# A change to a kernel

A Trainium2 kernel in Tile. Each change is traced through the code before it is run; then its result is given, and at the end why.

## The inputs

From the reference program:

~~~python
D_MODEL = 2048
BATCH = 1
SEQ = 256
DEPTH = 1
CHUNK = 64
N_BRANCH = 4
BRANCH = 512
CONV_W = 3
GLA_HEADS = 4
GLA_DK = 64
GLA_DV = 128
GLA_KEY = GLA_HEADS * GLA_DK
GLA_LOW_RANK = 16
GLA_LOGIT_NORM = 16.0
DIFF_HEADS = 4
DIFF_D = 64
Q_BLOCK = 128
RWKV_HEADS = 8
RWKV_HD = 64
RWKV_DECAY_LORA = 96
RWKV_AAA_LORA = 96
RWKV_MV_LORA = 64
RWKV_GATE_LORA = 256
D_FF = -(-8 * D_MODEL // (3 * 256)) * 256
RMS_EPS = 1e-6
HEAD_EPS = 1e-5
RWKV_GN_EPS = 64e-5
NEG_INF = -1e30
CONV_SIZES = (BRANCH, BRANCH, BRANCH)
GLA_SIZES = (GLA_KEY, GLA_KEY, GLA_HEADS * GLA_DV, BRANCH, GLA_LOW_RANK)
DIFF_SIZES = (DIFF_HEADS * 2 * DIFF_D,) * 3
RWKV_SIZES = (BRANCH, BRANCH, BRANCH, RWKV_DECAY_LORA, RWKV_AAA_LORA, RWKV_GATE_LORA)
GATE_SIZE = N_BRANCH * D_MODEL
TOP_SIZES = (sum(CONV_SIZES), sum(GLA_SIZES), sum(DIFF_SIZES), sum(RWKV_SIZES), GATE_SIZE)
N_IN = sum(TOP_SIZES)
kernel_name = 'hybrid_chunk_causal_gated_merge'
_first_inputs = setup_inputs
~~~

The reference program's inputs, by name, type and shape:

~~~text
x: float32 [1, 256, 2048]
norm_mix_pre: float32 [1, 2048]
w_in: float32 [1, 2048, 14800]
conv_w: float32 [1, 3, 512]
gla_wa2: float32 [1, 16, 256]
gla_ba: float32 [1, 256]
gla_norm: float32 [1, 128]
diff_lq1: float32 [1, 64]
diff_lk1: float32 [1, 64]
diff_lq2: float32 [1, 64]
diff_lk2: float32 [1, 64]
diff_norm: float32 [1, 128]
rw_mu: float32 [1, 1984]
rw_w0: float32 [1, 512]
rw_w2: float32 [1, 96, 512]
rw_a0: float32 [1, 512]
rw_a2: float32 [1, 96, 512]
rw_g2: float32 [1, 256, 512]
rw_kk: float32 [1, 512]
rw_ka: float32 [1, 512]
rw_rk: float32 [1, 512]
rw_lnw: float32 [1, 512]
rw_lnb: float32 [1, 512]
rw_v0: float32 [0, 512]
rw_v1: float32 [0, 512, 64]
rw_v2: float32 [0, 64, 512]
w_branch: float32 [1, 4, 512, 2048]
w_out: float32 [1, 2048, 2048]
norm_mix_post: float32 [1, 2048]
norm_ffn_pre: float32 [1, 2048]
w_gate: float32 [1, 2048, 5632]
w_up: float32 [1, 2048, 5632]
w_down: float32 [1, 5632, 2048]
norm_ffn_post: float32 [1, 2048]
~~~

## The kernel

This version passes the check below. Parts that the changes do not touch are left out, as marked.

~~~python
import math
import numpy as np
import concourse.bass as bass
import concourse.tile as tile
from concourse import mybir
F32 = mybir.dt.float32
F32R = mybir.dt.float32r
I32 = mybir.dt.int32
AF = mybir.ActivationFunctionType
ALU = mybir.AluOpType
AX = mybir.AxisListType
PSUM = bass.MemoryType.PSUM
# ... lines 13 to 19 left out
CCOL = {}
# ... lines 21 to 23 left out
    CCOL[_k] = (_n, _w)
# ... lines 25 to 61 left out
def rwkv_mixer(e, Zr, Zk, Zv, Zl, wa, g2, out_hi, out_lo):
    tc, nc = e.tc, e.nc
    V, S, G, T = nc.vector, nc.scalar, nc.gpsimd, nc.tensor
    vec, ident = e.vec, e.ident
    def m4(name, shape=(128, 4, 256), dt=F32):
        return e.M.tile(list(shape), dt, tag="m4", name=name)
    def pair(name, shape):
        return [m4(name, shape) for _ in range(2)]
    def vc(k, i, p=128):
        o = VCOL[k][0] + i
        return vec[:p, o:o + 1]
# ... lines 73 to 76 left out
    for q, (n, Z) in enumerate((("l", Zl), ("k", Zk), ("r", Zr), ("v", Zv))):
        t = m4("zm_" + n)
        mo = {"r": 0, "k": 4, "v": 8, "l": 12}[n]
        if n == "l":
            parts = [(96, 0, 2), (128, 2, 4)]
        else:
            parts = [(128, 0, 4)]
        for p, a, b in parts:
            V.tensor_tensor(t[:p, a:b, :], Z[:p, a:b, 0:256], Z[:p, a:b, 1:257], op=ALU.subtract)
            for i in range(a, b):
                V.scalar_tensor_tensor(t[:p, i, :], t[:p, i, :], vc("mu", mo + i, p), Z[:p, i, 1:257],
                                       op0=ALU.mult, op1=ALU.add)
# ... lines 89 to 94 left out
    for ft in range(4):
        ps = e.ps()
        T.matmul(ps[:, 0:256], wa[:96, 0, ft * 128:(ft + 1) * 128], zl[:96, 0, :], start=True, stop=True)
        S.activation(LW[:, ft, :], ps[:, 0:256], AF.Tanh, bias=half[:, ft:ft + 1], scale=0.5)
    for ft in range(4):
        ps = e.ps()
        T.matmul(ps[:, 0:256], wa[:96, 1, ft * 128:(ft + 1) * 128], zl[:96, 1, :], start=True, stop=True)
        S.activation(A[:, ft, :], ps[:, 0:256], AF.Tanh, bias=half[:, 4 + ft:5 + ft], scale=0.5)
    for ft in range(4):
        ps = e.ps()
        for j in range(2):
            T.matmul(ps[:, 0:256], g2[:, j, ft * 128:(ft + 1) * 128], zl[:, 2 + j, :], start=j == 0, stop=j == 1)
        S.copy(Gt[:, ft, :], ps[:, 0:256])
    ch = 0.5 * math.exp(-0.5)
    V.tensor_scalar(LW, LW, -ch, -ch, op0=ALU.mult, op1=ALU.add)
    C = m4("C")
    for ft in range(4):
        V.tensor_tensor_scan(C[:, ft, :], e.reset, LW[:, ft, :], 0.0, op0=ALU.mult, op1=ALU.add)
    Pm = m4("Pm")
    G.tensor_tensor(Pm, C, LW, op=ALU.subtract)
# ... lines 115 to 118 left out
    S.activation(Pi, C, AF.Exp, scale=-1.0)
    Pc = e.M.tile([128, 4, 4], F32, tag="Pc", name="Pc")
    G.tensor_copy(Pc, P.rearrange("p f (c t) -> p f c t", t=64)[:, :, :, 63])
    KK = m4("KK")
    G.tensor_tensor(KK, zm["k"], vb("kk", 256), op=ALU.mult)
    sq = m4("sq")
    S.activation(sq, KK, AF.Square)
    ps = e.ps()
    rn = e.M.tile([128, 2, 8], F32, tag="rn", name="rn")
    for i in range(2):
        for ft in range(4):
            T.matmul(ps[:, i * 8:i * 8 + 8], sq[:, ft, i * 128:(i + 1) * 128], e.sel[:, ft, :], start=ft == 0, stop=ft == 3)
    V.tensor_scalar(rn, ps[:, 0:16].rearrange("p (i h) -> p i h", i=2), 1e-24, None, op0=ALU.max)
    G.tensor_tensor(rn, rn, e.mhalf.unsqueeze(2).to_broadcast([128, 2, 8]), op=ALU.pow)
# ... lines 133 to 135 left out
    for fp in range(2):
        ps = e.ps()
        pv = ps.rearrange("p (f t) -> p f t", f=2)
        for f in range(2):
            ft = 2 * fp + f
            for i in range(2):
                T.transpose(pv[:, f, i * 128:(i + 1) * 128], RR[:, i, ft * 128:(ft + 1) * 128], ident)
        V.tensor_tensor(KK[:, 2 * fp:2 * fp + 2, :], KK[:, 2 * fp:2 * fp + 2, :], pv, op=ALU.mult)
    KP = m4("KP")
    V.tensor_scalar(KP, A, 0.5, -0.5, op0=ALU.mult, op1=ALU.add)
    for ft in range(4):
        V.tensor_scalar(KP[:, ft, :], KP[:, ft, :], vc("ka", ft), 1.0, op0=ALU.mult, op1=ALU.add)
    V.tensor_tensor(KP, KP, zm["k"], op=ALU.mult)
    V.tensor_scalar(A, A, 0.5, 0.5, op0=ALU.mult, op1=ALU.add)
    V.tensor_tensor(A, A, KK, op=ALU.mult)
    RK = m4("RK")
    G.tensor_tensor(RK, zm["r"], KP, op=ALU.mult)
    G.tensor_tensor(RK, RK, vb("rk", 256), op=ALU.mult)
    BV = m4("BV")
    for fp in range(2):
        ps = e.ps()
# ... lines 157 to 160 left out
    for fp in range(2):
# ... lines 162 to 164 left out
        V.tensor_tensor(o3(KB, 0), v3(A), v3(Pi), op=ALU.mult)
        G.tensor_tensor(o3(KB, 1), v3(KP), v3(Pi), op=ALU.mult)
        G.tensor_tensor(o3(QA, 1), v3(zm["r"]), v3(P), op=ALU.mult)
# ... lines 168 to 172 left out
    for c in range(4):
        ps = e.ps()
        for ft in range(4):
            if c == 0:
                T.transpose(ps[0:64, ft * 128:(ft + 1) * 128], vz[:, ft, 0:64], ident)
            else:
                T.transpose(ps[:, ft * 128:(ft + 1) * 128], vz[:, ft, c * 64 - 64:c * 64 + 64], ident)
# ... lines 180 to 184 left out
    for c in range(4):
        t = m4("AM", (128, 4, 2, 128))
        for hh in range(2):
            ps = e.ps()
            sl = slice(64 * hh, 64 * hh + 64)
# ... lines 190 to 194 left out
    for c in range(4):
        ps = e.ps()
        for ft in range(4):
            T.transpose(ps[:, ft * 128:(ft + 1) * 128], kb(ft, c), ident)
# ... lines 199 to 208 left out
    G.memset(NN, 0.0)
    nf = NN.rearrange("p a b -> p (a b)")
    G.memset(nf[:, 0:1024:33], 1.0)
    for k in range(31, 0, -1):
        w = 32 - k
        G.tensor_tensor(tmp[:, 0:k, 0:w], D[:, 0:k, k:k + 1].to_broadcast([64, k, w]),
                        NN[:, k:k + 1, k:32].to_broadcast([64, k, w]), op=ALU.mult)
        G.tensor_tensor(NN[:, 0:k, k:32], NN[:, 0:k, k:32], tmp[:, 0:k, 0:w], op=ALU.add)
# ... lines 217 to 227 left out
    for hf in range(2):
        ms = slice(16 * hf, 16 * hf + 16)
        N = N2t[hf]
        G.memset(N[32:64, :, 0:32], 0.0)
        nc.gpsimd.dma_start(N[0:32, :, 0:32], nd[16 * hf:16 * hf + 16].rearrange("m s t -> s m t"))
        nc.gpsimd.dma_start(N[32:64, :, 32:64], nd[32 + 16 * hf:48 + 16 * hf].rearrange("m s t -> s m t"))
        Zt = m4("Zt", (32, 16, 32))
        ps = e.ps()
        for mm in range(16):
            m = hf * 16 + mm
            T.matmul(ps[0:32, mm * 32:(mm + 1) * 32], AM[m // 8][0:32, m % 8, 32:64], T1[:, m, :], start=True, stop=True)
        V.tensor_copy(Zt, ps[0:32].rearrange("p (m x) -> p m x", m=16))
        ps = e.ps()
        for mm in range(16):
            T.matmul(ps[0:32, mm * 32:(mm + 1) * 32], Zt[:, mm, :], N2[:, hf * 16 + mm, :], start=True, stop=True)
        V.tensor_copy(N[0:32, :, 32:64], ps[0:32].rearrange("p (m x) -> p m x", m=16))
    hp = e.tc.high_priority(offset=2 * e.boost)
    hp.__enter__()
    pf = [e.psl(), e.psl()]
    Sb = None
    for c in range(4):
# ... lines 249 to 256 left out
        X = e.M.tile([128, 8, 64], F32, tag="X", name="X", bufs=2)
        V.tensor_copy(X[0:64], p1[0:64].rearrange("p (h v) -> p h v", h=8))
        p2 = e.ps()
        for h in range(8):
            T.matmul(p2[0:64, h * 64:(h + 1) * 64], N2t[c // 2][:, (c % 2) * 8 + h, :], X[0:64, h, :], start=True, stop=True)
# ... lines 262 to 265 left out
        if c < 3:
# ... lines 267 to 270 left out
            MP = e.M.tile([128, 4, 128], F32, tag="MP", name="MP", bufs=1)
            G.tensor_tensor(MP, e.bones.unsqueeze(1).to_broadcast([128, 4, 128]), Pc[:, :, c:c + 1].to_broadcast([128, 4, 128]), op=ALU.mult)
            Sn = e.M.tile([128, 4, 128], F32, tag="Sb", name="Sb", bufs=2)
# ... lines 274 to 276 left out
            else:
                V.tensor_tensor(Sn, p3v, Sb, op=ALU.add)
# ... lines 279 to 282 left out
        O = X
        Oq = e.M.tile([128, 8, 64], F32, tag="Oq", name="Oq", bufs=1)
        st = e.M.tile([128, 2, 8], F32, tag="st", name="st", bufs=2)
        r = slice(64, 128)
        ov = p1[r].rearrange("p (h v) -> p h v", h=8)
        S.copy(O[r], ov)
        V.tensor_reduce(st[r, 0], O[r], axis=AX.X, op=ALU.add)
        V.tensor_scalar(st[r, 0], st[r, 0], 1.0 / 64, None, op0=ALU.mult)
        V.tensor_tensor(O[r], O[r], st[r, 0].unsqueeze(2).to_broadcast([64, 8, 64]), op=ALU.subtract)
        S.activation(Oq[r], O[r], AF.Square)
        V.tensor_reduce(st[r, 1], Oq[r], axis=AX.X, op=ALU.add)
        V.tensor_scalar(st[r, 1], st[r, 1], 1.0 / 64, 64e-5, op0=ALU.mult, op1=ALU.add)
        G.tensor_tensor(st[r, 1], st[r, 1], e.mhalf[64:128].to_broadcast([64, 8]), op=ALU.pow)
        V.tensor_tensor(O[r], O[r], st[r, 1].unsqueeze(2).to_broadcast([64, 8, 64]), op=ALU.mult)
        for ft in range(4):
            T.transpose(pf[ft // 2][:, (ft % 2) * 256 + c * 64:(ft % 2) * 256 + c * 64 + 64],
                        O[r, 2 * ft:2 * ft + 2, :].rearrange("p h v -> p (h v)"), ident[64:128, 64:128])
        if c < 3:
            hp = e.tc.high_priority(offset=2 * e.boost)
# ... lines 302 to 304 left out
    for ft in range(4):
        V.tensor_scalar(OF[:, ft, :], pf[ft // 2][:, (ft % 2) * 256:(ft % 2) * 256 + 256], vc("lnw", ft), vc("lnb", ft),
                        op0=ALU.mult, op1=ALU.add)
    G.tensor_tensor(OF, OF, BV, op=ALU.add)
    G.tensor_tensor(OF, OF, Gt, op=ALU.mult)
    S.copy(out_hi, OF)
    V.tensor_tensor(out_lo, OF, out_hi.bitcast(F32), op=ALU.subtract)
FMAX = 3.4028234663852886e38
def split_out(e, ps, gain, hi, lo):
    e.nc.scalar.activation(hi, ps, AF.Copy, scale=gain)
    e.nc.vector.scalar_tensor_tensor(lo, ps, gain, hi.bitcast(F32), op0=ALU.mult, op1=ALU.subtract)
def head_norm_out(e, po, i, mul, ot, scale4):
    nc = e.nc
    V, S = nc.vector, nc.scalar
    sq = e.T_.tile([128, 512], F32, tag="hsq", name="hsq")
    V.tensor_scalar(sq, po, 2.0 ** 64, -(2.0 ** 64), op0=ALU.min, op1=ALU.max)
    S.activation(sq, sq, AF.Square, scale=2.0 ** -8)
    st = e.T_.tile([128, 4], F32, tag="hst", name="hst", bufs=2)
    ok = e.T_.tile([128, 4], F32, tag="hok", name="hok", bufs=2)
    V.tensor_reduce(st, sq.rearrange("p (h x) -> p h x", h=4), axis=AX.X, op=ALU.add)
    top = FMAX * 2.0 ** -16
    V.tensor_scalar(ok, st, top, None, op0=ALU.is_le)
    V.tensor_scalar(st, st, top, 2.0 ** 16 * scale4 / 128.0, op0=ALU.min, op1=ALU.mult)
    V.tensor_scalar(st, st, scale4 * 1e-5, None, op0=ALU.add)
    e.nc.gpsimd.tensor_tensor(st, st, e.mhalf.to_broadcast([128, 4]), op=ALU.pow)
    V.tensor_tensor(st, st, ok, op=ALU.mult)
    for h in range(4):
        s = slice(h * 128, (h + 1) * 128)
# ... lines 333 to 336 left out
def to_features(e, ot, gain, hi, lo):
    T = e.nc.tensor
    for fp in range(2):
        ps = e.ps()
        for f in range(2):
            ft = 2 * fp + f
            for i in range(2):
                T.transpose(ps[:, f * 256 + i * 128:f * 256 + i * 128 + 128], ot[:, i, ft * 128:(ft + 1) * 128], e.ident)
        split_out(e, ps, gain, hi[:, 2 * fp:2 * fp + 2].rearrange("p f t -> p (f t)"),
                  lo[:, 2 * fp:2 * fp + 2].rearrange("p f t -> p (f t)"))
def gla_mixer(e, q, k, wl, v, g, wa2, out_hi, out_lo):
    nc = e.nc
    V, S, G, T = nc.vector, nc.scalar, nc.gpsimd, nc.tensor
    def m2(name):
        return e.M.tile([128, 2, 256], F32, tag="m2", name=name)
    o = VCOL["ba"][0]
    ps = e.ps()
# ... lines 354 to 356 left out
    for j in range(2):
        S.activation(x[:, j], ps[:, j * 256:(j + 1) * 256], AF.Abs, bias=e.vec[:, o + j:o + j + 1])
        V.tensor_scalar(la[:, j], ps[:, j * 256:(j + 1) * 256], e.vec[:, o + j:o + j + 1], 0.0, op0=ALU.add, op1=ALU.min)
    S.activation(x, x, AF.Exp, scale=-1.0)
    V.tensor_scalar(h, x, 2.0, None, op0=ALU.add)
    V.reciprocal(h, h)
    V.tensor_tensor(x, x, h, op=ALU.mult)
    V.tensor_tensor(s2, x, x, op=ALU.mult)
    V.tensor_scalar(h, s2, 1.0 / 17, None, op0=ALU.mult)
    for n in (15, 13, 11, 9, 7, 5, 3):
        V.scalar_tensor_tensor(h, h, 1.0 / n, s2, op0=ALU.add, op1=ALU.mult)
    V.scalar_tensor_tensor(x, h, 1.0, x, op0=ALU.add, op1=ALU.mult)
    V.tensor_scalar(la, la, 1.0 / 16, None, op0=ALU.mult)
    V.scalar_tensor_tensor(la, x, -0.125, la, op0=ALU.mult, op1=ALU.add)
    cum = m2("cum")
    for j in range(2):
        V.tensor_tensor_scan(cum[:, j], e.reset, la[:, j], 0.0, op0=ALU.mult, op1=ALU.add)
    scd = e.M.tile([128, 2, 2, 2, 128], F32, tag="m4", name="scd")
    scx = e.M.tile([128, 2, 2, 128], F32, tag="m2", name="scx")
    halves = (slice(0, 64), slice(64, 128))
    qk = m2("qk")
    G.tensor_tensor(qk, q, k, op=ALU.mult)
    ps = e.ps()
# ... lines 380 to 384 left out
    for hh in range(2):
        for i in range(2):
            for j in range(2):
                V.tensor_scalar(scd[:, hh, i, j], e.ident, dg[:, i, j, hh:hh + 1], None, op0=ALU.mult)
    for lv in range(6):
# ... lines 390 to 395 left out
        S.activation(d, d, AF.Exp, scale=-1.0)
        V.tensor_tensor(qe, q, d, op=ALU.mult)
        G.tensor_tensor(ke, k, d, op=ALU.mult)
        ps = e.ps2()
# ... lines 400 to 412 left out
    V.tensor_tensor(qe, q, eq, op=ALU.mult)
    V.tensor_tensor(ke, k, ek, op=ALU.mult)
    ps = e.ps2()
# ... lines 416 to 425 left out
    ps = e.ps2()
# ... lines 427 to 430 left out
    th = e.M.tile([128, 2, 512], F32, tag="m4", name="th")
    S.activation(th, g, AF.Sigmoid)
    G.tensor_tensor(th, th, g, op=ALU.mult)
    ot = e.M.tile([128, 2, 512], F32, tag="m4", name="ot")
    for i in range(2):
        po = e.ps()
        for hd in range(4):
            hs = slice(hd * 128, (hd + 1) * 128)
# ... lines 439 to 445 left out
def diff_mixer(e, q, k, v, lq, out_hi, out_lo):
    nc = e.nc
    V, S, G, T = nc.vector, nc.scalar, nc.gpsimd, nc.tensor
# ... lines 449 to 451 left out
    V.tensor_reduce(lam[:, 0:2], lp, axis=AX.X, op=ALU.add)
    S.activation(lam[:, 0:2], lam[:, 0:2], AF.Exp)
    V.tensor_tensor(lam[:, 2:3], lam[:, 0:1], lam[:, 1:2], op=ALU.subtract)
    V.tensor_scalar(lam[:, 2:3], lam[:, 2:3], LAMBDA_INIT, None, op0=ALU.add)
    ot = e.M.tile([128, 2, 512], F32, tag="m4", name="ot")
    for i in range(2):
        n = 128 * (i + 1)
        p = e.M.tile([128, 8, n], F32, tag="m8" if i else "m4", name="p")
        for hp in range(2):
            ps = e.ps2()
            for m in range(2):
                sl = slice(64 * m, 64 * m + 64)
                for f in range(2):
                    T.matmul(ps[:, m, f * n:(f + 1) * n], q[sl, 2 * hp + f, i * 128:(i + 1) * 128], k[sl, 2 * hp + f, 0:n], start=True, stop=True)
            for f in range(2):
                h = 2 * hp + f
                V.scalar_tensor_tensor(p[:, 2 * h:2 * h + 2], e.dist[:, i, 0:n].unsqueeze(1).to_broadcast([128, 2, n]), 4.0 ** -(h + 1),
                                       ps[:, :, f * n:(f + 1) * n], op0=ALU.mult, op1=ALU.add)
        st = e.T_.tile([128, 8], F32, tag="st8", name="st8", bufs=2)
        V.tensor_reduce(st, p, axis=AX.X, op=ALU.max)
        V.tensor_tensor(p, p, st.unsqueeze(2).to_broadcast([128, 8, n]), op=ALU.subtract)
        S.activation(p, p, AF.Exp)
        sm = e.T_.tile([128, 4, 2], F32, tag="sm8", name="sm8", bufs=2)
        V.tensor_reduce(sm.rearrange("p h m -> p (h m)"), p, axis=AX.X, op=ALU.add)
        V.reciprocal(sm, sm)
        V.tensor_scalar(sm[:, :, 1], sm[:, :, 1], lam[:, 2:3], None, op0=ALU.mult)
        pt = e.M.tile([128, i + 1, 4, 128], F32, tag="m4", name="pt")
# ... lines 479 to 481 left out
        for kt in range(i + 1):
            ps = e.ps()
            for h in range(4):
                T.transpose(ps[:, h * 128:(h + 1) * 128], p[:, 2 * h, kt * 128:(kt + 1) * 128], e.ident)
            S.copy(pt[:, kt].rearrange("p h t -> p (h t)"), ps)
        po = e.ps()
        for h in range(4):
            for kt in range(i + 1):
                T.matmul(po[:, h * 128:(h + 1) * 128], pt[:, kt, h], v[:, kt, h * 128:(h + 1) * 128], start=kt == 0, stop=kt == i)
# ... lines 491 to 493 left out
def conv_mixer(e, cu, b, rB, y, out_hi, out_lo):
    nc = e.nc
    V, S = nc.vector, nc.scalar
    o = VCOL["conv"][0]
    for ft in range(4):
        w = [e.vec[:, o + 4 * j + ft:o + 4 * j + ft + 1] for j in range(3)]
        V.tensor_scalar(y[:, ft], cu[:, ft, 0:256], w[0], None, op0=ALU.mult)
        V.scalar_tensor_tensor(y[:, ft], cu[:, ft, 1:257], w[1], y[:, ft], op0=ALU.mult, op1=ALU.add)
        V.scalar_tensor_tensor(y[:, ft], cu[:, ft, 2:258], w[2], y[:, ft], op0=ALU.mult, op1=ALU.add)
    for p in range(2):
        V.tensor_tensor(y[:, 2 * p:2 * p + 2], y[:, 2 * p:2 * p + 2], b[p], op=ALU.mult)
# ... lines 505 to 526 stand in the diff
    V, S, G, T = nc.vector, nc.scalar, nc.gpsimd, nc.tensor
    e = Env()
    e.tc, e.nc = tc, nc
    e.boost, e.mix, e.nraw, e.nhi = 200000, 100000, 4, 3
    mm = T.matmul
    with ExitStack() as ctx:
        base = ctx.enter_context(tc.tile_pool(name="base", bufs=1))
        ring = ctx.enter_context(tc.tile_pool(name="ring", bufs=1))
        hpool = ctx.enter_context(tc.tile_pool(name="hpool", bufs=1))
# ... lines 536 to 538 left out
        stream = Stream(e, ring)
        def bank():
            return mmp.tile([128, 512], F32, tag="mm", name="mm", bufs=4)
        vec = base.tile([128, NVEC], F32, name="vec")
        e.vec = vec
        half = base.tile([128, 8], F32, name="half")
        e.half = half
        ident = base.tile([128, 128], F32, name="ident")
        e.ident = ident
        e.mhalf = base.tile([128, 1], F32, name="mhalf")
        V.memset(e.mhalf, -0.5)
        S.copy(half[:, 0:1], e.mhalf)
        def vc(k, i):
            o = VCOL[k][0] + i
            return vec[:, o:o + 1]
# ... lines 554 to 565 stand in the diff
                            kt = 2 * c + k
                            ah, al = lhs(kt)
                            for i_ in range(2) if i is None else (i,):
                                ts = slice(i_ * 128, (i_ + 1) * 128)
                                mm(banks[i_], ah[:, ts], hi[:, k, :], start=kt == 0, stop=False)
# ... lines 571 to 581 stand in the diff
                        ps = banks[j // 2][:wd, (j % 2) * 256:(j % 2) * 256 + 256]
                        first, last = kt == 0 and j % 2 == 0, kt == 15
                        cs = slice(o, o + wd)
                        mm(ps, hi[:, k, cs], hT_hi[:, kt, :], start=first, stop=False, skip_group_check=True)
                        mm(ps, hi[:, k, cs], hT_lo[:, kt, :], start=False, stop=False, skip_group_check=True)
                        mm(ps, lo[:, k, cs], hT_hi[:, kt, :], start=False, stop=last, skip_group_check=True)
        def lhs_h(kt):
            return hT_hi[:, kt, :], hT_lo[:, kt, :]
        hT_hi = hpool.tile([128, 16, 256], F32R, tag="hT_hi", name="hT_hi")
# ... lines 591 to 627 stand in the diff
                rr = e.M.tile([128, 2, 128], F32, tag="m4", name="rr")
                for i in range(2):
                    V.tensor_copy(rr[:, i], rst[:, i:i + 1].to_broadcast([128, 128]))
                    T.transpose(ps[:, i * 128:(i + 1) * 128], rr[:, i], ident)
                V.tensor_copy(rB, ps[:, 0:256])
                V.tensor_tensor(rB2, rB, rB, op=ALU.mult)
        with ExitStack() as mctx:
# ... lines 635 to 638 left out
            def cc(k):
                a, w = CCOL[k]
# ... lines 641 to 648 left out
            e.T_ = mc
            e.ps = lambda: mps.tile([128, 512], F32, tag="ps", name="ps", bufs=2)
            def gt_tile():
                return PB.tile([128, 1032], F32, tag="gt", name="gt", bufs=3)
            def out_pair(tag):
                return [PB.tile([128, 4, 256], F32R, tag=tag, name="oT", bufs=2) for _ in range(2)]
# ... lines 655 to 667 stand in the diff
                            if first:
                                V.tensor_tensor(cs, gt[:, i], bk[i], op=ALU.mult)
                            else:
                                V.tensor_tensor(gt[:, i], gt[:, i], bk[i], op=ALU.mult)
                                G.tensor_tensor(cs, cs, gt[:, i], op=ALU.add)
                    if done:
# ... lines 674 to 677 left out
            with ExitStack() as rctx:
                R = rctx.enter_context(tc.tile_pool(name="R", bufs=1))
                pl = rctx.enter_context(tc.tile_pool(name="pl", bufs=1, space=PSUM))
                e.M = TagPool(R, {"m4": 16})
                e.psl = lambda: pl.tile([128, 512], F32, tag="psl", name="psl", bufs=2)
                Z = {}
                wa = e.M.tile([128, 2, 512], F32, tag="m4", name="wa")
                g2 = e.M.tile([128, 2, 512], F32, tag="m4", name="g2")
                with tc.high_priority(offset=3 * e.boost):
                    idle = e.M.tile([128, 256], F32, tag="m4", name="idle")
                    V.memset(idle, 0.0)
                    ps = e.ps()
                    for _ in range(8):
                        mm(ps[:, 0:256], idle[:, 0:128], idle, start=True, stop=True)
                def first_x(kc):
                    for q in {0: (0,), 1: (1,), 3: (2,), 5: (3,)}.get(kc, ()):
                        x_piece(q)
                def then_tables(q):
                    def f(kc):
                        with tc.high_priority(offset=e.boost):
# ... lines 698 to 713 stand in the diff
                        V.tensor_scalar(half, vec[:, o:o + 8], 0.5, None, op0=ALU.mult)
                        V.tensor_tensor(z[:96, 0:2, 1:257], two(bk[0])[:96], rb2(rB, slice(0, 96)), op=ALU.mult)
# ... lines 716 to 722 stand in the diff
                with tc.high_priority(offset=e.mix):
                    rwkv_mixer(e, Z["r"], Z["k"], Z["v"], Z["l"], wa, g2, *oT_rwkv)
            oT = out_pair("oA")
            ct = gt_tile()[:, 0:1024].rearrange("p (f t) -> p f t", f=4)
            cu = gt_tile().rearrange("p (f t) -> p f t", f=4)
# ... lines 728 to 742 stand in the diff
                P = sctx.enter_context(tc.tile_pool(name="S1", bufs=1))
                p2 = sctx.enter_context(tc.tile_pool(name="p2", bufs=1, space=PSUM))
                e.ps2 = lambda: p2.tile([128, 2, 512], F32, tag="ps2", name="ps2", bufs=1)
                e.M = TagPool(P, {"m4": 5, "m2": 13})
                oT = out_pair("oA")
# ... lines 748 to 761 stand in the diff
                gla_mixer(e, q, k, glw, vg[0], vg[1], wa2, *oT)
            oT_gla = oT
            gates_and_branch(3, oT_rwkv, False)
            with ExitStack() as sctx:
                P = sctx.enter_context(tc.tile_pool(name="S2", bufs=1))
                p2 = sctx.enter_context(tc.tile_pool(name="p2", bufs=1, space=PSUM))
                e.ps2 = lambda: p2.tile([128, 2, 512], F32, tag="ps2", name="ps2", bufs=1)
                e.M = TagPool(P, {"m4": 6, "m8": 1})
                oT = out_pair("oR")
                qk = []
# ... lines 772 to 784 stand in the diff
            L = mctx.enter_context(tc.tile_pool(name="L", bufs=1))
            tp = mctx.enter_context(tc.tile_pool(name="tp", bufs=1, space=PSUM))
            mT_hi = L.tile([128, 16, 256], F32R, name="mT_hi")
            mT_lo = L.tile([128, 16, 256], F32R, name="mT_lo")
            xs = L.tile([128, 2, 2048], F32, name="xs")
            gain = L.tile([128, 2048], F32, name="gain")
            mg = L.tile([128, 2, 2048], F32, name="mg")
            sq = L.tile([128, 512], F32, name="sq", bufs=1)
# ... lines 793 to 796 left out
            def merged(g):
                with tc.high_priority(offset=e.boost):
                    for kp in (2 * g, 2 * g + 1):
                        ps = tbank[kp % 2]().rearrange("p (k t) -> p k t", k=2)
                        for k in range(2):
                            for i in range(2):
                                T.transpose(ps[:, k, i * 128:(i + 1) * 128], acc[:, i, (2 * kp + k) * 128:(2 * kp + k + 1) * 128], ident)
                        hi = mT_hi[:, 2 * kp:2 * kp + 2]
                        S.copy(hi, ps)
                        V.tensor_tensor(mT_lo[:, 2 * kp:2 * kp + 2], ps, hi.bitcast(F32), op=ALU.subtract)
            gates_and_branch(1, oT_gla, False)
            nc.gpsimd.dma_start(xs, xr)
            nc.gpsimd.dma_start(gain, post_mix.unsqueeze(0).to_broadcast([128, 2048]))
# ... lines 810 to 816 stand in the diff
                        S.activation(sq, bk[i], AF.Square, accum_out=ssq[:, i, g:g + 1])
                        V.tensor_tensor(mg[:, i, cs], bk[i], gain[:, cs], op=ALU.mult)
            x2 = acc
            h2_hi = hpool.tile([128, 16, 256], F32R, tag="hT_hi", name="h2_hi")
            h2_lo = hpool.tile([128, 16, 256], F32R, tag="hT_lo", name="h2_lo")
            def residual(g, i, pool):
                cs = slice(g * 512, (g + 1) * 512)
                if pool:
                    S.activation(x2[:, i, cs], mg[:, i, cs], AF.Copy, scale=s1c[:, i:i + 1])
                    G.tensor_tensor(x2[:, i, cs], x2[:, i, cs], xs[:, i, cs], op=ALU.add)
                else:
                    V.scalar_tensor_tensor(x2[:, i, cs], mg[:, i, cs], (s1c if g else s1)[:, i:i + 1], xs[:, i, cs], op0=ALU.mult, op1=ALU.add)
            with tc.high_priority(offset=2 * e.boost):
                for i in range(2):
                    with tc.high_priority(offset=2 * e.boost):
                        V.tensor_reduce(s1[:, i:i + 1], ssq[:, i], axis=AX.X, op=ALU.add)
# ... lines 833 to 835 left out
                    for k in range(4):
                        T.transpose(ps[:, k], x2[:, i, k * 128:(k + 1) * 128], ident)
                    for k in range(4):
                        ts = slice(i * 128, (i + 1) * 128)
                        split_out(e, ps[:, k], vc("ffn", k), h2_hi[:, k, ts], h2_lo[:, k, ts])
            with tc.high_priority(offset=e.boost):
                V.tensor_copy(s1c, s1)
                for g in range(1, 4):
                    residual(g, 0, True)
                    residual(g, 1, g == 3)
                    for kp in (2 * g, 2 * g + 1):
                        ps = tbank[kp % 2]().rearrange("p (k t) -> p k t", k=2)
                        for i in range(2):
                            for k in range(2):
                                T.transpose(ps[:, k, i * 128:(i + 1) * 128], x2[:, i, (2 * kp + k) * 128:(2 * kp + k + 1) * 128], ident)
                        for k in range(2):
                            kt = 2 * kp + k
                            split_out(e, ps[:, k], vc("ffn", kt), h2_hi[:, kt], h2_lo[:, kt])
            r2 = base.tile([128, 2, 2], F32, name="r2")
            for i in range(2):
                for g in range(4):
                    S.activation(xs[:, 1, 1536:2048], x2[:, i, g * 512:(g + 1) * 512], AF.Square, accum_out=ssq[:, i, g:g + 1])
                V.tensor_reduce(r2[:, i, 0:1], ssq[:, i], axis=AX.X, op=ALU.add)
            rms(r2[:, :, 0], 2048.0, 1e-6)
            V.tensor_tensor(r2[:, :, 1], r2[:, :, 0], r2[:, :, 0], op=ALU.mult)
        with ExitStack() as fctx:
            F = fctx.enter_context(tc.tile_pool(name="F", bufs=1))
            aT = F.tile([128, 44, 256], F32, name="aT")
            gain = F.tile([128, 2048], F32, name="gain2")
            nc.gpsimd.dma_start(gain, post_ffn.unsqueeze(0).to_broadcast([128, 2048]))
            with tc.tile_pool(name="tq", bufs=1, space=PSUM) as tq:
                for g in range(11):
# ... lines 868 to 878 stand in the diff
                        ps = tq.tile([128, 2, 256], F32, tag="tq", name="tq", bufs=4)
                        for k in range(2):
                            for i in range(2):
                                T.transpose(ps[:, k, i * 128:(i + 1) * 128], sg[:, i, (2 * kp + k) * 128:(2 * kp + k + 1) * 128], ident)
                        S.copy(aT[:, 4 * g + 2 * kp:4 * g + 2 * kp + 2], ps)
            wd = fctx.enter_context(tc.tile_pool(name="wd", bufs=1, space=PSUM))
            fg = F.tile([128, 2, 2048], F32, name="fg")
            sq = F.tile([128, 512], F32, name="sqf", bufs=2)
            ssq = F.tile([128, 2, 4], F32, name="ssqf")
            s1 = F.tile([128, 2], F32, name="s1f")
            for hf in range(2):
                bk = [[(bank() if j == 0 else wd.tile([128, 512], F32, tag="wd", name="wd", bufs=4)) for i in range(2)] for j in range(2)]
                def activations(kc):
                    ah = F.tile([128, 2, 256], F32R, tag="ah", name="ah", bufs=3)
                    al = F.tile([128, 2, 256], F32R, tag="al", name="al", bufs=3)
                    S.copy(ah, aT[:, 2 * kc:2 * kc + 2])
# ... lines 895 to 901 stand in the diff
                    for k in range(2):
                        kt = 2 * kc + k
                        mm(bk[j][i], ah[:, k, ts], hi[:, k, :], start=kt == 0, stop=False)
                        mm(bk[j][i], ah[:, k, ts], lo[:, k, :], start=False, stop=False)
                        mm(bk[j][i], al[:, k, ts], hi[:, k, :], start=False, stop=kt == 43)
                last = 20 if hf == 1 else 22
                for kc in range(last):
                    a = activations(kc)
                    for j in range(2):
                        ch = chunk(kc, j)
                        for i in range(2):
                            products(kc, a, ch, j, i)
                if hf == 1:
                    wide = [hpool.tile([128, 16, 256], F32R, tag=t, name="wl").rearrange("p (c k x) n -> p c k (x n)", c=4, k=2)
                            for t in ("hT_hi", "hT_lo")]
                    al_, ch_ = {}, {}
                    for kc in (20, 21):
                        al_[kc] = activations(kc)
                        for j in range(2):
                            ch_[kc, j] = chunk(kc, j, [t[:, 2 * (kc - 20) + j] for t in wide])
                    for i in range(2):
                        for j in range(2):
                            for kc in (20, 21):
                                products(kc, al_[kc], ch_[kc, j], j, i)
                for i in range(2):
                    for j in range(2):
                        g = 2 * hf + j
                        cs = slice(g * 512, (g + 1) * 512)
                        S.activation(sq, bk[j][i], AF.Square, accum_out=ssq[:, i, g:g + 1])
                        V.tensor_tensor(fg[:, i, cs], bk[j][i], gain[:, cs], op=ALU.mult)
            outr = out.rearrange("(i p) d -> p i d", p=128)
            for i in range(2):
                with tc.high_priority(offset=e.boost):
                    V.tensor_reduce(s1[:, i:i + 1], ssq[:, i], axis=AX.X, op=ALU.add)
                    rms(s1[:, i:i + 1], 2048.0, 1e-6)
                for g in range(4):
                    cs = slice(g * 512, (g + 1) * 512)
                    if g == 1:
                        S.activation(fg[:, i, cs], fg[:, i, cs], AF.Copy, scale=s1[:, i:i + 1])
                        G.tensor_tensor(fg[:, i, cs], fg[:, i, cs], x2[:, i, cs], op=ALU.add)
                    else:
                        V.scalar_tensor_tensor(fg[:, i, cs], fg[:, i, cs], s1[:, i:i + 1], x2[:, i, cs], op0=ALU.mult, op1=ALU.add)
                    (nc.sync, nc.scalar)[g % 2].dma_start(outr[:, i, cs], fg[:, i, cs])
class TagPool:
    def __init__(self, pool, bufs):
        self.pool, self.bufs = pool, bufs
    def tile(self, shape, dt, tag, name, bufs=None):
        return self.pool.tile(shape, dt, tag=tag, name=name, bufs=self.bufs.get(tag, bufs or 1))
def vec_table(a):
    v = np.zeros((128, NVEC), np.float32)
    def put(k, x):
        o, w = VCOL[k]
        v[:, o:o + w] = x.reshape(w, 128).T
    mu = a["rw_mu"][0]
    mp = np.zeros((16, 128), np.float32)
    mp[:12] = mu[:1536].reshape(12, 128)
    mp[12, :96] = mu[1536:1632]
    mp[13, :96] = mu[1632:1728]
    mp[14:] = mu[1728:].reshape(2, 128)
    put("mu", mp)
    for k, n in (("w0", "rw_w0"), ("a0", "rw_a0"), ("kk", "rw_kk"), ("ka", "rw_ka"), ("rk", "rw_rk"), ("lnw", "rw_lnw"),
                 ("lnb", "rw_lnb"), ("ba", "gla_ba"), ("gnorm", "gla_norm"), ("dnorm", "diff_norm"),
# ... lines 964 to 973 stand in the diff
        "vec": vec_table(a), "cst": const_table(), "lev": level_table(),
    }
def kernel(**inputs):
    import concourse.bacc as _bacc
    from concourse.bass_utils import run_bass_kernel_spmd as _run
    nc = _bacc.Bacc("TRN2", target_bir_lowering=False, num_devices=1)
    arrays, args = {}, []
    for name, a in device_inputs({k: np.asarray(v) for k, v in inputs.items()}).items():
        a = np.ascontiguousarray(a)
        arrays[f"in_{name}_dram"] = a
        args.append(nc.dram_tensor(f"in_{name}_dram", a.shape, mybir.dt.from_np(a.dtype), kind="ExternalInput").ap())
    args.append(nc.dram_tensor("out_0_dram", (256, 2048), F32, kind="ExternalOutput").ap())
    with tile.TileContext(nc, schedule_with_timeline_sim=True) as tc:
        hybrid_kernel(tc, *args)
    r = _run(nc, [arrays], core_ids=[0])
    return r.results[0]["out_0_dram"].reshape(1, 256, 2048)
~~~

## The check

Each version is built for the chip and then run in the instruction-level simulator with its race detector on. The run must end, and the outputs must be finite and agree with the reference within bounds. A version can fail by a data race, a semaphore race, a deadlock, NaN or inf, wrong values, a read of memory that it has not written, or a refusal by the build. The simulator fills memory that was never written with NaN and refuses most reads of bytes that still belong to an earlier tile. Tile gives a tile its slot at its first write; tiles of one tag take their slots in the order in which the code first writes them, while other ready work may be reordered; a deadlock over slots is found when the kernel is built.

## Change 1, to the kernel above

~~~diff
--- before.py
+++ after.py
@@ -505,22 +505,20 @@
         V.tensor_tensor(y[:, 2 * p:2 * p + 2], y[:, 2 * p:2 * p + 2], rB.unsqueeze(1).to_broadcast([128, 2, 256]), op=ALU.mult)
     S.copy(out_hi, y)
     V.tensor_tensor(out_lo, y, out_hi.bitcast(F32), op=ALU.subtract)
+COL = {"c0": 0, "c1": 1, "c2": 2, "gqk": 3, "gv": 4, "dq": 6, "dv": 8, "rr": 9, "rk": 10, "rv": 11, "gate": 12}
 class Stream:
     def __init__(self, e, ring):
         self.e, self.ring = e, ring
-    def chunk(self, parts, w, into=None):
+    def chunk(self, ap, w=512, into=None):
         e, nc = self.e, self.e.nc
         with e.tc.high_priority(offset=e.boost):
             raw = self.ring.tile([128, 2, 512], F32, tag="raw", name="raw", bufs=e.nraw)
-            for c, ap in parts:
-                nc.sync.dma_start(raw[:, :, c:c + ap.shape[2]], ap)
+            nc.sync.dma_start(raw[:, :, :w], ap)
             hi, lo = into or [self.ring.tile([128, 2, 512], F32R, tag=t, name=t, bufs=e.nhi) for t in ("hi", "lo")]
             nc.scalar.copy(hi[:, :, :w], raw[:, :, :w])
             nc.vector.tensor_tensor(lo[:, :, :w], raw[:, :, :w], hi[:, :, :w].bitcast(F32), op=ALU.subtract)
         return hi, lo
-def rows(w, k0, c0, width):
-    return w[k0:k0 + 256, c0:c0 + width].rearrange("(k p) n -> p k n", p=128)
-def hybrid_kernel(tc, x, w_in, w_branch, w_out, w_gate, w_up, w_down, post_mix, post_ffn, wa2_d, w2_d, a2_d, g2_d, lq_d,
+def hybrid_kernel(tc, x, xt, w_l, w_in, w_branch, w_out, w_gate, w_up, w_down, post_mix, post_ffn, wa2_d, w2_d, a2_d, g2_d, lq_d,
                   vec_d, cst_d, lev_d, out):
     from contextlib import ExitStack
     nc = tc.nc
@@ -554,12 +552,11 @@
         def rms(ssum, n, eps):
             V.tensor_scalar(ssum, ssum, 1.0 / n, eps, op0=ALU.mult, op1=ALU.add)
             G.tensor_tensor(ssum, ssum, e.mhalf.to_broadcast(list(ssum.shape)), op=ALU.pow)
-        def gemm_tok(w, lhs, k_rows, c0, banks, pairs=()):
-            nk = k_rows // 128
+        def gemm_tok(w, lhs, nk, banks, pairs=()):
             kc = 0
             while kc < nk // 2:
                 run = [kc, kc + 1] if kc in pairs else [kc]
-                ch = [stream.chunk([(0, rows(w, c * 256, c0, 512))], 512) for c in run]
+                ch = [stream.chunk(w(c)) for c in run]
                 for i in range(2) if len(run) > 1 else (None,):
                     for c, (hi, lo) in zip(run, ch):
                         for k in range(2):
@@ -571,11 +568,13 @@
                                 mm(banks[i_], ah[:, ts], lo[:, k, :], start=False, stop=False)
                                 mm(banks[i_], al[:, ts], hi[:, k, :], start=False, stop=kt == nk - 1)
                 kc += len(run)
-        def gemm_feat(parts, w, tiles, banks, before=None):
+        def columns(w, g):
+            return lambda kc: w[kc, g]
+        def gemm_feat(src, w, tiles, banks, before=None):
             for kc in range(8):
                 if before:
                     before(kc)
-                hi, lo = stream.chunk([(c, rows(w_in, kc * 256, c0, wd)) for c, c0, wd in parts], w)
+                hi, lo = stream.chunk(src(kc), w)
                 for k in range(2):
                     kt = 2 * kc + k
                     for j, (o, wd) in enumerate(tiles):
@@ -591,37 +590,37 @@
         hT_lo = hpool.tile([128, 16, 256], F32R, tag="hT_lo", name="hT_lo")
         acc = accp.tile([128, 2, 2048], F32, name="acc")
         xr = x.rearrange("(i p) d -> p i d", p=128)
-        ssx = base.tile([128, 2, 4], F32, name="ssx")
+        ones = base.tile([128, 1], F32, name="ones")
+        V.memset(ones, 1.0)
         rst = base.tile([128, 2], F32, name="rst")
         rB = base.tile([128, 256], F32, name="rB")
         rB2 = base.tile([128, 256], F32, name="rB2")
         rb2 = lambda t, p=slice(0, 128): t[p].unsqueeze(1).to_broadcast([p.stop - p.start, 2, 256])
+        xT = acc.rearrange("p i (k t) -> p (i k) t", t=256)
         def x_piece(q):
             with tc.high_priority(offset=e.boost * (1 if q else 2)):
                 if q == 0:
-                    nc.sync.dma_start(ident, cst_d[:, CCOL["ident"][0]:CCOL["ident"][0] + 128])
+                    nc.sync.dma_start(xT[:, 0:2], xt[:, 0:2])
                     nc.sync.dma_start(vec, vec_d)
-                    for c in (0, 256):
-                        nc.sync.dma_start(acc[:, :, c:c + 256], xr[:, :, c:c + 256])
+                    nc.sync.dma_start(xT[:, 2:4], xt[:, 2:4])
                 else:
-                    cs = slice(q * 512, (q + 1) * 512)
-                    nc.sync.dma_start(acc[:, :, cs], xr[:, :, cs])
-                for j in range(2):
-                    ps = (e.psl if j else e.ps)().rearrange("p (k t) -> p k t", k=2)
-                    for k in range(2):
-                        kt = 4 * q + 2 * j + k
-                        for i in range(2):
-                            T.transpose(ps[:, k, i * 128:(i + 1) * 128], acc[:, i, kt * 128:(kt + 1) * 128], ident)
-                    for k in range(2):
-                        kt = 4 * q + 2 * j + k
-                        split_out(e, ps[:, k], vc("pre", kt), hT_hi[:, kt], hT_lo[:, kt])
+                    nc.sync.dma_start(xT[:, 4 * q:4 * q + 4], xt[:, 4 * q:4 * q + 4])
+                for kt in range(4 * q, 4 * q + 4):
+                    split_out(e, xT[:, kt], vc("pre", kt), hT_hi[:, kt], hT_lo[:, kt])
         def x_norm():
             with tc.high_priority(offset=e.mix):
+                sq = [e.M.tile([128, 4, 256], F32, tag="m4", name="sqx") for _ in range(2)]
                 for q in range(4):
-                    for i in range(2):
-                        sq = e.M.tile([128, 512], F32, tag="m4", name="sqx")
-                        S.activation(sq, acc[:, i, q * 512:(q + 1) * 512], AF.Square, accum_out=ssx[:, i, q:q + 1])
-                V.tensor_reduce(rst, ssx, axis=AX.X, op=ALU.add)
+                    t = sq[min(q, 1)]
+                    G.tensor_tensor(t, xT[:, 4 * q:4 * q + 4], xT[:, 4 * q:4 * q + 4], op=ALU.mult)
+                    if q:
+                        G.tensor_tensor(sq[0], sq[0], t, op=ALU.add)
+                for n in (2, 1):
+                    G.tensor_tensor(sq[0][:, 0:n], sq[0][:, 0:n], sq[0][:, n:2 * n], op=ALU.add)
+                ps = e.ps()
+                for i in range(2):
+                    mm(ps[:, i:i + 1], sq[0][:, 0, i * 128:(i + 1) * 128], ones, start=True, stop=True)
+                V.tensor_copy(rst, ps[:, 0:2])
                 V.tensor_scalar(rst, rst, 1.0 / 2048.0, 1e-6, op0=ALU.mult, op1=ALU.add)
                 G.tensor_tensor(rst, rst, e.mhalf.to_broadcast([128, 2]), op=ALU.pow)
                 ps = e.ps()
@@ -655,13 +654,13 @@
             def gates_and_branch(n, oT, first, done=None):
                 for g in range(4):
                     bk = [bank(), bank()]
-                    gemm_tok(w_in, lhs_h, 2048, 6608 + n * 2048 + g * 512, bk)
+                    gemm_tok(columns(w_in, COL["gate"] + 4 * n + g), lhs_h, 16, bk)
                     gt = gt_tile()[:, 0:1024].rearrange("p (i n) -> p i n", i=2)
                     with tc.high_priority(offset=e.boost):
                         for i in range(2):
                             S.activation(gt[:, i], bk[i], AF.Sigmoid, scale=rst[:, i:i + 1])
                     bk = [bank(), bank()]
-                    gemm_tok(w_branch[n], lambda kt: (oT[0][:, kt], oT[1][:, kt]), 512, g * 512, bk)
+                    gemm_tok(columns(w_branch[n], g), lambda kt: (oT[0][:, kt], oT[1][:, kt]), 4, bk)
                     with tc.high_priority(offset=e.boost):
                         for i in range(2):
                             cs = acc[:, i, g * 512:(g + 1) * 512]
@@ -698,16 +697,17 @@
                             for dst, src in tables.get((q, kc), ()):
                                 nc.sync.dma_start(dst, src)
                     return f
-                tables = {("k", 1): [(wa[:96, 0], w2_d), (wa[:96, 1], a2_d)], ("k", 4): [(g2, g2_d.rearrange("(j p) n -> p j n", p=128))],
+                tables = {("k", 0): [(ident, cst_d[:, CCOL["ident"][0]:CCOL["ident"][0] + 128])],
+                          ("k", 1): [(wa[:96, 0], w2_d), (wa[:96, 1], a2_d)], ("k", 4): [(g2, g2_d.rearrange("(j p) n -> p j n", p=128))],
                           ("r", 0): [(cst, cst_d[:, 128:])], ("r", 4): [(wa2[96:112], wa2_d)],
                           ("v", 0): [(lq, lq_d.unsqueeze(0).to_broadcast([128, 4, 64]))], ("v", 4): [(lev32, lev_d)]}
-                for q, c0 in (("l", 6160), ("k", 5136), ("r", 4624), ("v", 5648)):
+                for q, c0 in (("l", None), ("k", COL["rk"]), ("r", COL["rr"]), ("v", COL["rv"])):
                     z = e.M.tile([128, 4, 257], F32, tag="m4", name="Z")
                     Z[q] = z
                     G.memset(z[:, :, 0:1], 0.0)
                     bk = [bank(), bank()]
                     if q == "l":
-                        gemm_feat([(0, 6160, 96), (96, 3072, 16), (112, 6256, 352)], 464,
+                        gemm_feat(lambda kc: w_l[kc], 464,
                                   [(0, 112), (112, 96), (208, 128), (336, 128)], bk, before=first_x)
                         x_norm()
                         o = VCOL["w0"][0]
@@ -716,7 +716,7 @@
                         V.tensor_tensor(glw[96:112], bk[0][96:112, 0:256], rB[96:112], op=ALU.mult)
                         V.tensor_tensor(z[:, 2:4, 1:257], two(bk[1]), rb2(rB), op=ALU.mult)
                     else:
-                        gemm_feat([(0, c0, 512)], 512, [(128 * j, 128) for j in range(4)], bk, before=then_tables(q))
+                        gemm_feat(columns(w_in, c0), 512, [(128 * j, 128) for j in range(4)], bk, before=then_tables(q))
                         for p in range(2):
                             V.tensor_tensor(z[:, 2 * p:2 * p + 2, 1:257], two(bk[p]), rb2(rB), op=ALU.mult)
                 V.tensor_copy(e.lev, lev32)
@@ -728,15 +728,15 @@
             G.memset(cu[:, :, 0:2], 0.0)
             bk = [bank(), bank()]
             ctiles = [(128 * j, 128) for j in range(4)]
-            gemm_feat([(0, 512, 512)], 512, ctiles, bk)
+            gemm_feat(columns(w_in, COL["c1"]), 512, ctiles, bk)
             for p in range(2):
                 V.tensor_tensor(ct[:, 2 * p:2 * p + 2], two(bk[p]), rb2(rB2), op=ALU.mult)
             bk = [bank(), bank()]
-            gemm_feat([(0, 1024, 512)], 512, ctiles, bk)
+            gemm_feat(columns(w_in, COL["c2"]), 512, ctiles, bk)
             for p in range(2):
                 V.tensor_tensor(cu[:, 2 * p:2 * p + 2, 2:258], ct[:, 2 * p:2 * p + 2], two(bk[p]), op=ALU.mult)
             bk = [bank(), bank()]
-            gemm_feat([(0, 0, 512)], 512, ctiles, bk)
+            gemm_feat(columns(w_in, COL["c0"]), 512, ctiles, bk)
             conv_mixer(e, cu, [two(b) for b in bk], rB, ct, *oT)
             gates_and_branch(0, oT, True)
             with ExitStack() as sctx:
@@ -748,14 +748,14 @@
                 q = e.M.tile([128, 2, 256], F32, tag="m2", name="q")
                 k = e.M.tile([128, 2, 256], F32, tag="m2", name="k")
                 bk = [bank(), bank()]
-                gemm_feat([(0, 1536, 512)], 512, ctiles, bk)
+                gemm_feat(columns(w_in, COL["gqk"]), 512, ctiles, bk)
                 V.scalar_tensor_tensor(q, two(bk[0]), 0.125, rb2(rB), op0=ALU.mult, op1=ALU.mult)
                 V.tensor_tensor(k, two(bk[1]), rb2(rB), op=ALU.mult)
                 vg = []
                 for c in range(2):
                     t = e.M.tile([128, 2, 512], F32, tag="m4", name="vg")
                     bk = [bank(), bank()]
-                    gemm_tok(w_in, lhs_h, 2048, 2048 + 512 * c, bk)
+                    gemm_tok(columns(w_in, COL["gv"] + c), lhs_h, 16, bk)
                     for i in range(2):
                         S.activation(t[:, i], bk[i], AF.Copy, scale=rst[:, i:i + 1])
                     vg.append(t)
@@ -772,13 +772,13 @@
                 for c in range(2):
                     t = e.M.tile([128, 4, 256], F32, tag="m4", name="qk")
                     bk = [bank(), bank()]
-                    gemm_feat([(0, 3088 + 512 * c, 512)], 512, ctiles, bk)
+                    gemm_feat(columns(w_in, COL["dq"] + c), 512, ctiles, bk)
                     for p in range(2):
                         V.scalar_tensor_tensor(t[:, 2 * p:2 * p + 2], two(bk[p]), 0.125 if c == 0 else 1.0, rb2(rB), op0=ALU.mult, op1=ALU.mult)
                     qk.append(t)
                 v = e.M.tile([128, 2, 512], F32, tag="m4", name="v")
                 bk = [bank(), bank()]
-                gemm_tok(w_in, lhs_h, 2048, 4112, bk)
+                gemm_tok(columns(w_in, COL["dv"]), lhs_h, 16, bk)
                 for i in range(2):
                     S.activation(v[:, i], bk[i], AF.Copy, scale=rst[:, i:i + 1])
                 diff_mixer(e, qk[0], qk[1], v, lq, *oT)
@@ -810,7 +810,7 @@
             gates_and_branch(2, oT, False, merged)
             for g in range(4):
                 bk = [bank(), bank()]
-                gemm_tok(w_out, lambda kt: (mT_hi[:, kt], mT_lo[:, kt]), 2048, g * 512, bk, (6,) if g == 3 else ())
+                gemm_tok(columns(w_out, g), lambda kt: (mT_hi[:, kt], mT_lo[:, kt]), 16, bk, (6,) if g == 3 else ())
                 cs = slice(g * 512, (g + 1) * 512)
                 with tc.high_priority(offset=(3 if g == 3 else 0) * e.boost):
                     for i in range(2):
@@ -868,11 +868,11 @@
                     bg, bu = [bank(), bank()], [bank(), bank()]
                     lhs2 = lambda kt: (h2_hi[:, kt], h2_lo[:, kt])
                     sg = F.tile([128, 2, 512], F32, tag="sg", name="sg", bufs=2)
-                    gemm_tok(w_gate, lhs2, 2048, g * 512, bg, (0,) if g == 0 else ())
+                    gemm_tok(columns(w_gate, g), lhs2, 16, bg, (0,) if g == 0 else ())
                     for i in range(2):
                         S.activation(sg[:, i], bg[i], AF.Sigmoid, scale=r2[:, i, 0:1])
                         V.scalar_tensor_tensor(sg[:, i], bg[i], r2[:, i, 1:2], sg[:, i], op0=ALU.mult, op1=ALU.mult)
-                    gemm_tok(w_up, lhs2, 2048, g * 512, bu)
+                    gemm_tok(columns(w_up, g), lhs2, 16, bu)
                     for i in range(2):
                         V.tensor_tensor(sg[:, i], sg[:, i], bu[i], op=ALU.mult)
                     for kp in range(2):
@@ -895,7 +895,7 @@
                     V.tensor_tensor(al, aT[:, 2 * kc:2 * kc + 2], ah.bitcast(F32), op=ALU.subtract)
                     return ah, al
                 def chunk(kc, j, into=None):
-                    return stream.chunk([(0, rows(w_down, kc * 256, hf * 1024 + j * 512, 512))], 512, into)
+                    return stream.chunk(w_down[kc, 2 * hf + j], 512, into)
                 def products(kc, a, ch, j, i):
                     (ah, al), (hi, lo) = a, ch
                     ts = slice(i * 128, (i + 1) * 128)
@@ -964,10 +964,17 @@
                  ("pre", "norm_mix_pre"), ("ffn", "norm_ffn_pre"), ("conv", "conv_w")):
         put(k, a[n][0])
     return v
+def chunks(w, n=512):
+    k = w.shape[0]
+    return w.reshape(k // 256, 2, 128, -1, n).transpose(0, 3, 2, 1, 4)
 def device_inputs(a):
+    x, wi = a["x"][0], a["w_in"][0]
     return {
-        "x": a["x"][0], "w_in": a["w_in"][0], "w_branch": a["w_branch"][0], "w_out": a["w_out"][0],
-        "w_gate": a["w_gate"][0], "w_up": a["w_up"][0], "w_down": a["w_down"][0],
+        "x": x, "xt": x.T.reshape(16, 128, 256).transpose(1, 0, 2),
+        "w_l": chunks(np.concatenate([wi[:, 6160:6256], wi[:, 3072:3088], wi[:, 6256:6608]], 1), 464)[:, 0],
+        "w_in": chunks(np.concatenate([wi[:, :3072], wi[:, 3088:6160], wi[:, 6608:]], 1)),
+        "w_branch": np.stack([chunks(w) for w in a["w_branch"][0]]), "w_out": chunks(a["w_out"][0]),
+        "w_gate": chunks(a["w_gate"][0]), "w_up": chunks(a["w_up"][0]), "w_down": chunks(a["w_down"][0]),
         "post_mix": a["norm_mix_post"][0], "post_ffn": a["norm_ffn_post"][0],
         "wa2": a["gla_wa2"][0], "w2": a["rw_w2"][0], "a2": a["rw_a2"][0], "g2": a["rw_g2"][0],
         "lq": np.stack([a["diff_" + n][0] for n in ("lq1", "lk1", "lq2", "lk2")]),
~~~

### Trace

1. Hunks, in the diff's order.
 - `COL` is added; `Stream.chunk` takes one AP and issues one DMA into `raw` (tags `raw`, `hi`, `lo`). `rows` goes away, and the signature gains `xt, w_l`.
 - `gemm_tok` takes a chunk function and a tile count. `gemm_feat` takes `src`, and `columns` is added.
 - `x_piece` and `x_norm`: `ssx` is dropped and `ones` is added. `xT` is a view of `acc`, the 32 transposes of x go away, and so does the DMA into `ident`. The sum of squares moves to GpSimd and TensorE (tags `m4`, `ps`).
 - The `tables` entry `("k", 0)` now loads `ident`.
 - The calls are renamed to `columns(...)`.
 - `chunks` and `device_inputs` lay out the weights and `xt`.

2. Chunk layout. `chunks` reshapes `[K, N]` to `(K/256, 2, 128, N/512, 512)` and transposes by `(0, 3, 2, 1, 4)`, giving `(kc, g, 128, 2, 512)`.
 `w[kc, g]` is therefore `[128, 2, 512]`, with partition p and half k holding row `kc*256 + k*128 + p`. The old `rows` gave the same through `"(k p) n -> p k n"`.
 For `w_l`, `[:, 0]` leaves `(8, 128, 2, 464)`, matching `raw[:, :, :464]`. `w_down` is `(22, 4, ...)`: the last trip, kc=21, hf=1, j=1, reads `[21, 3]`, in bounds. `w_gate` has 5632/512 = 11 groups for g up to 10. `w_branch[n]` is `(2, 4, ...)`, and `nk` 4 gives kc 0 and 1.

3. Do the `COL` numbers match the old offsets? The repacked matrix is `wi[:, :3072]` (groups 0 to 5), `3088:6160` (groups 6 to 11) and `6608:` (from 12).
 - c0/c1/c2 are 0, 512, 1024; gqk is 1536; gv is 2048 and 2560.
 - dq is group 6 at 3088 and 7 at 3600; dv is 8 at 4112; rr is 9 at 4624; rk is 10 at 5136; rv is 11 at 5648.
 - The gate group `12 + 4n + g` is `6608 + 2048n + 512g`; its last is 27, and 12 + 8192/512 = 28 groups exist.
 All equal the removed constants. `w_l` joins 96 + 16 + 352 columns in the order of the old three parts.

4. Argument order: the dictionary runs x, xt, w_l, w_in, w_branch, w_out, w_gate, w_up, w_down, then the rest, the same as the signature. `np.ascontiguousarray` settles the transposed strides.

5. `xT`: `acc` is `[128, 2, 2048]`; with t=256, k is 8 and the stride of i is 2048 = 8*256, so `(i k)` merges into 16 tiles. `xt[p, kt, t]` is `x[t, kt*128+p]`, just what the removed transposes produced.
 For q=0 the DMAs fill tiles 0:2 and 2:4 and load `vec`; for q=3 one fills 12:16. `split_out` then reads `xT[:, kt]` and `vc("pre", kt)`, both written earlier in the code. All its operands start at partition 0, so the quadrant rule for two SBUF inputs is kept.
 Can `acc` be overwritten too early? The first `cs` write is in `gates_and_branch(0, oT, True)`, later in the code, and Tile orders it behind these reads.

6. `x_norm` arithmetic. q=0 squares into `sq[0]`. q=1, 2 and 3 square into `sq[1]` and add it to `sq[0]`. The n=2 trip folds 4 slots to 2, and n=1 folds 2 to 1.
 Each `mm(ps[:, i:i+1], ..., ones, ...)` sums over 128 partitions for 128 tokens: `[128,128]` stationary, `[128,1]` moving. The second `start=True` clears bits but not data in the bank, as the Trainium skill's PSUM page says, so column 0 survives and nothing accumulates later. GpSimd reads only SBUF here; VectorE copies `ps` to `rst`.
 Tag `m4` has 16 slots; `wa`, `g2`, `idle`, one `Z`, two `sqx` and `rr` take 7.

7. The moved `ident` load: who writes it before its first read? The removed line in `x_piece` was `nc.sync.dma_start(ident, cst_d[...])`, at q=0, ahead of everything. The new writer is the `("k", 0)` table entry, run by `then_tables("k")` inside the `gemm_feat` of q="k".
 The loop is `for q, c0 in (("l", None), ("k", ...), ...)`. Trip one, q="l", runs `gemm_feat(..., before=first_x)` and then `x_norm()`. `first_x` calls only `x_piece`, which no longer writes `ident`.

8. Does `x_norm` still use `ident`? Its unchanged tail has `V.tensor_copy(rr[:, i], rst[:, i:i + 1].to_broadcast([128, 128]))` and then `T.transpose(ps[:, i * 128:(i + 1) * 128], rr[:, i], ident)`, for i=0 and 1. So two transposes traced in trip "l" read all of `ident`, `[128, 128]`. The DMA that fills it is traced in trip "k", after them.

9. Could the priority lift the DMA ahead? `then_tables` traces it under `e.boost` = 200000, against 100000 in `x_norm`. Priority picks among ready work; dependencies follow the traced order. Traced this way the pair is a write after a read, so the DMA is made to follow the transposes, and no edge makes the transposes wait for the data.
 Is there another writer of `ident`? The printed code has only the allocation `ident = base.tile([128, 128], F32, name="ident")`. The other constant load, `cst_d[:, 128:]`, goes to `cst`. The left-out lines cannot be read; the removed `x_piece` DMA shows where the passing code filled it.
 The transposes therefore read memory never written. Their result goes to `rB`, which scales every projection. As the tile takes its slot at its first write, a build-time stop is also conceivable, but the fault is the same read.

10. Remaining places. `psl` is no longer used before `pf`; its two slots then go to `pf` alone. The `chunk` with `into` still gets `[128, 2, 512]` views from `wide`. The `pairs` path calls `w(c)` for two c values with three `hi`/`lo` slots, as before in count. Nothing else is open.

11. Weighing: layouts, columns and sums all agree. The one fault is the order of `ident`: both transposes in `x_norm` come before its only printed writer, on every schedule. The forecast is a read of unwritten memory, met at the first transpose of `rr`; a refusal or stop in the build over the slotless tile is the lesser possibility.

Verdict before the run: it reads memory that it has not written, or goes out of bounds (chance of passing: 4 in 100).

### Result

The version read memory that it had not written, or went out of bounds.

~~~text
RuntimeError: Attempt to read data for sbuf tensor ident_74 (id: 8) accessed memory that's uninitialized
~~~

## Trying a fix

Steps 7 to 9 already found this fault: the message's uninitialized tensor `ident_74` is the tile `ident`, filled only by the `("k", 0)` entry after `x_norm` uses it. A repair must load it earlier; `x_piece(0)`, after the `xT` pieces, does so without delaying those loads.

~~~diff
--- before.py
+++ after.py
@@ -604,4 +604,5 @@
                     nc.sync.dma_start(vec, vec_d)
                     nc.sync.dma_start(xT[:, 2:4], xt[:, 2:4])
+                    nc.sync.dma_start(ident, cst_d[:, CCOL["ident"][0]:CCOL["ident"][0] + 128])
                 else:
                     nc.sync.dma_start(xT[:, 4 * q:4 * q + 4], xt[:, 4 * q:4 * q + 4])
@@ -698,6 +699,5 @@
                                 nc.sync.dma_start(dst, src)
                     return f
-                tables = {("k", 0): [(ident, cst_d[:, CCOL["ident"][0]:CCOL["ident"][0] + 128])],
-                          ("k", 1): [(wa[:96, 0], w2_d), (wa[:96, 1], a2_d)], ("k", 4): [(g2, g2_d.rearrange("(j p) n -> p j n", p=128))],
+                tables = {("k", 1): [(wa[:96, 0], w2_d), (wa[:96, 1], a2_d)], ("k", 4): [(g2, g2_d.rearrange("(j p) n -> p j n", p=128))],
                           ("r", 0): [(cst, cst_d[:, 128:])], ("r", 4): [(wa2[96:112], wa2_d)],
                           ("v", 0): [(lq, lq_d.unsqueeze(0).to_broadcast([128, 4, 64]))], ("v", 4): [(lev32, lev_d)]}
~~~

The DMA into `ident` is now traced in trip "l", at `x_piece(0)`, before `x_norm`, so both transposes of `rr` wait for it, and every later reader follows. It is still issued once and takes no new space. What remains open is whether the first fault hid another, in the repacked weights, the `sqx` sums, or slot order under the changed priorities. The layouts and counts agree on recount, so a pass is likely. Chance of passing: 88 in 100.

The patched version passed the check.

The run confirms that loading `ident` in `x_piece(0)` cures the fault; the patched version was not run on a chip. The cause's "filled only by" holds for the printed lines. Its "without delaying those loads" is unproven: the DMA is traced after the two `xT` pieces of q=0 but ahead of those for q=1 to 3. The patch gives up the change's later `ident` load; `first_x` at `kc == 7` is another place still ahead of `x_norm()`.

## Why change 1 failed

The deciding rule is that dependencies follow the traced accesses: a write traced after a read waits for the read, and nothing makes the read wait for the data. It comes from how Tile records accesses. Before the change the load was the first DMA of `x_piece(0)`, ahead of every printed reader. The message does not name the reader; the two transposes of `rr` are the only readers of `ident` traced between `x_piece(0)` and the `("k", 0)` entry, and moving the load ahead of them made the version pass.

On a chip (not run) the transposes would use whatever bytes lay in `ident`, making `rB` wrong. `rB` scales the feature-major projections, so the output would be wrong too.

The trace in hindsight. The forecast was right, by the true cause. Steps 7 and 8 decided it.

Step 9 is false in "which scales every projection": `rB` scales feature-major ones, and its square `rB2` scales `ct`, while `gemm_tok` results such as `vg` and the gates are scaled by `rst`, which is computed before the transposes.

Step 9's doubt about a build-time stop is settled: the program was built and the read was refused when run. The patched version supports the layout, column and sum checks of steps 2 to 6, since the repair leaves what they check as it was, apart from the added DMA in `x_piece`.

Step 9 also noted that left-out lines could hold another writer; the message shows that none wrote the bytes in time.

To carry over. When a change moves the load of a shared constant such as an identity to a later place in the code, list every remaining reader, including unchanged tails of rewritten helpers, and check that the new write is traced before the first of them; a higher priority does not reverse the traced order of two accesses to the same bytes of which one is a write.
